# Rescheduling the gate transposes, the combine matmuls and the prompt residuals inside the MoE expert-block loop

A Trainium2 kernel in raw Bass, reviewed for correctness before it was run.

## The reference

~~~python
import math
import jax, jax.numpy as jnp
from jax import lax
import numpy as np
D_MODEL = 1024
BATCH = 1
SEQ = 256
DEPTH = 1
DEC_BATCH = 8
DEC_SEQ = 4
PAST_LEN = 2048
PAGE_SIZE = 128
HG_HEADS = 8
HG_DK = 128
HG_DV = 128
HG_DIM = HG_HEADS * HG_DK
HG_CHUNK = 32
SSD_EXPAND = 2
SSD_INNER = SSD_EXPAND * D_MODEL
SSD_HEADDIM = 64
SSD_HEADS = SSD_INNER // SSD_HEADDIM
SSD_GROUPS = 4
SSD_HPG = SSD_HEADS // SSD_GROUPS
SSD_STATE = 128
CONV_K = 4
CONV_DIM = SSD_INNER + 2 * SSD_GROUPS * SSD_STATE
SSD_CHUNK = 64
N_EXPERTS = 32
TOP_K = 4
D_FF = D_MODEL
SWIGLU_LIMIT = 7.0
SWIGLU_ALPHA = 1.702
MOE_BLOCK = 128
ALPHA = (2.0 * DEPTH) ** 0.25
BETA = (8.0 * DEPTH) ** -0.25
LN_EPS = 1e-5
RMS_EPS = 1e-6
IN_SPLITS = (HG_DIM, HG_DIM, HG_DIM, HG_DIM, SSD_INNER, CONV_DIM, SSD_HEADS, D_MODEL, D_MODEL)
N_IN = sum(IN_SPLITS)
kernel_name = 'hgrn2_mamba2_moe_deepnorm_step'
def _split_cols(a, sizes):
    idx = np.cumsum(sizes)[:-1].tolist()
    return jnp.split(a, idx, axis=-1)
def layer_norm(x, g, b):
    xf = x.astype(jnp.float32)
    mu = jnp.mean(xf, axis=-1, keepdims=True)
    var = jnp.mean(jnp.square(xf - mu), axis=-1, keepdims=True)
    return ((xf - mu) * lax.rsqrt(var + LN_EPS) * g + b).astype(x.dtype)
def rms_norm(x, w):
    xf = x.astype(jnp.float32)
    return xf * lax.rsqrt(jnp.mean(xf * xf, axis=-1, keepdims=True) + RMS_EPS) * w
def _to_chunks(a, c):
    b, l = a.shape[:2]
    return jnp.swapaxes(a.reshape((b, l // c, c) + a.shape[2:]), 0, 1)
def _from_chunks(a):
    n, b, c = a.shape[:3]
    return jnp.swapaxes(a, 0, 1).reshape((b, n * c) + a.shape[3:])
def hgrn2_recurrence(q, k, v, log_f, s0):
    c = math.gcd(q.shape[1], HG_CHUNK)
    causal = jnp.tril(jnp.ones((c, c), bool))[None, :, :, None, None]
    def step(s, inp):
        qc, kc, vc, lf = inp
        bcum = jnp.cumsum(lf, axis=1)
        o_inter = jnp.einsum('bthk,bhkv->bthv', qc * jnp.exp(bcum), s)
        decay = jnp.exp(jnp.where(causal, bcum[:, :, None] - bcum[:, None], -jnp.inf))
        scores = jnp.einsum('bthk,btshk->bths', qc, decay * kc[:, None])
        o_intra = jnp.einsum('bths,bshv->bthv', scores, vc)
        blast = bcum[:, -1]
        s_new = jnp.exp(blast)[..., None] * s + jnp.einsum('bshk,bshv->bhkv', kc * jnp.exp(blast[:, None] - bcum), vc)
        return s_new, o_inter + o_intra
    xs = (_to_chunks(q, c), _to_chunks(k, c), _to_chunks(v, c), _to_chunks(log_f, c))
    s_fin, o = lax.scan(step, s0, xs)
    return _from_chunks(o), s_fin
def ssd_recurrence(x, dt, a, bm, cm, h0):
    c = math.gcd(x.shape[1], SSD_CHUNK)
    causal = jnp.tril(jnp.ones((c, c), bool))[None, :, :, None, None]
    def step(h, inp):
        xc, dtc, bc, cc = inp
        acum = jnp.cumsum(dtc * a, axis=1)
        seg = jnp.exp(jnp.where(causal, acum[:, :, None] - acum[:, None], -jnp.inf))
        cb = jnp.einsum('btgn,bsgn->btsg', cc, bc)
        w = cb[..., None] * seg * dtc[:, None]
        y_intra = jnp.einsum('btsgr,bsgrp->btgrp', w, xc)
        y_inter = jnp.einsum('btgn,bgrpn->btgrp', cc, h) * jnp.exp(acum)[..., None]
        alast = acum[:, -1]
        wdec = jnp.exp(alast[:, None] - acum) * dtc
        h_new = jnp.exp(alast)[..., None, None] * h + jnp.einsum('bsgr,bsgn,bsgrp->bgrpn', wdec, bc, xc)
        return h_new, y_intra + y_inter
    xs = (_to_chunks(x, c), _to_chunks(dt, c), _to_chunks(bm, c), _to_chunks(cm, c))
    h_fin, y = lax.scan(step, h0, xs)
    return _from_chunks(y), h_fin
def causal_dwconv(u, prev, w, b):
    L = u.shape[1]
    full = jnp.concatenate([prev.astype(u.dtype), u], axis=1)
    out = b + w[0] * full[:, 0:L]
    for j in range(1, CONV_K):
        out = out + w[j] * full[:, j:j + L]
    return out, full[:, -(CONV_K - 1):]
def mixer_block(x, s_hg, h_ssm, conv_prev, lb, w_in, hg_norm_w, hg_proj, conv_w, conv_b,
                dt_bias, a_log, d_skip, ssd_norm_w, ssd_proj, w_out):
    B, L, _ = x.shape
    f32 = jnp.float32
    q, fr, iv, g, z, xbc, dt, gate_a, gate_b = _split_cols(x @ w_in, IN_SPLITS)
    q = jax.nn.silu(q.astype(f32)).reshape(B, L, HG_HEADS, HG_DK)
    lbh = lb.astype(f32).reshape(HG_HEADS, HG_DK)
    log_f = jnp.logaddexp(jnp.log(lbh), jnp.log1p(-lbh) + jax.nn.log_sigmoid(fr.astype(f32).reshape(B, L, HG_HEADS, HG_DK)))
    k = -jnp.expm1(log_f)
    v = iv.astype(f32).reshape(B, L, HG_HEADS, HG_DV)
    o, s_hg_new = hgrn2_recurrence(q, k, v, log_f, s_hg.astype(f32))
    o = rms_norm(o, hg_norm_w.reshape(HG_HEADS, HG_DV)).reshape(B, L, HG_DIM) * jax.nn.sigmoid(g.astype(f32))
    out_a = o.astype(x.dtype) @ hg_proj
    xbc, conv_new = causal_dwconv(xbc, conv_prev, conv_w, conv_b)
    xbc = jax.nn.silu(xbc.astype(f32))
    xs, bm, cm = _split_cols(xbc, (SSD_INNER, SSD_GROUPS * SSD_STATE, SSD_GROUPS * SSD_STATE))
    xs = xs.reshape(B, L, SSD_GROUPS, SSD_HPG, SSD_HEADDIM)
    bm = bm.reshape(B, L, SSD_GROUPS, SSD_STATE)
    cm = cm.reshape(B, L, SSD_GROUPS, SSD_STATE)
    dt = jax.nn.softplus(dt.astype(f32) + dt_bias).reshape(B, L, SSD_GROUPS, SSD_HPG)
    a = -jnp.exp(a_log.astype(f32)).reshape(SSD_GROUPS, SSD_HPG)
    h0 = h_ssm.astype(f32).reshape(B, SSD_GROUPS, SSD_HPG, SSD_HEADDIM, SSD_STATE)
    y, h_new = ssd_recurrence(xs, dt, a, bm, cm, h0)
    y = y + d_skip.reshape(SSD_GROUPS, SSD_HPG)[..., None] * xs
    y = y.reshape(B, L, SSD_GROUPS, SSD_INNER // SSD_GROUPS) * jax.nn.silu(z.astype(f32)).reshape(B, L, SSD_GROUPS, SSD_INNER // SSD_GROUPS)
    y = rms_norm(y, ssd_norm_w.reshape(SSD_GROUPS, SSD_INNER // SSD_GROUPS)).reshape(B, L, SSD_INNER)
    out_b = y.astype(x.dtype) @ ssd_proj
    merged = jax.nn.sigmoid(gate_a) * out_a + jax.nn.sigmoid(gate_b) * out_b
    h_new = h_new.reshape(B, SSD_HEADS, SSD_HEADDIM, SSD_STATE)
    return merged @ w_out, s_hg_new.astype(s_hg.dtype), h_new.astype(h_ssm.dtype), conv_new
def moe_ffn(x, router_w, router_b, w_gu, b_gu, w_down, b_down):
    B, L, D = x.shape
    T = B * L
    S = T * TOP_K
    f32 = jnp.float32
    xt = x.reshape(T, D)
    logits = (xt @ router_w + router_b).astype(f32)
    top_v, top_e = lax.top_k(logits, TOP_K)
    gates = jax.nn.softmax(top_v, axis=-1)
    e_slot = top_e.reshape(S).astype(jnp.int32)
    tok_slot = jnp.arange(S, dtype=jnp.int32) // TOP_K
    order = jnp.argsort(e_slot)
    e_sorted = e_slot[order]
    counts = jnp.bincount(e_slot, length=N_EXPERTS).astype(jnp.int32)
    start = jnp.cumsum(counts) - counts
    padded = (counts + MOE_BLOCK - 1) // MOE_BLOCK * MOE_BLOCK
    pend = jnp.cumsum(padded)
    pstart = pend - padded
    dest_sorted = (pstart[e_sorted] + jnp.arange(S, dtype=jnp.int32) - start[e_sorted]).astype(jnp.int32)
    dest = jnp.zeros((S,), jnp.int32).at[order].set(dest_sorted)
    n_blocks = (S + N_EXPERTS * (MOE_BLOCK - 1) + MOE_BLOCK - 1) // MOE_BLOCK
    buf = jnp.zeros((n_blocks * MOE_BLOCK, D), x.dtype).at[dest].set(xt[tok_slot])
    block_e = jnp.minimum(jnp.searchsorted(pend, jnp.arange(n_blocks, dtype=jnp.int32) * MOE_BLOCK, side='right'), N_EXPERTS - 1)
    def expert(args):
        xb, e = args
        gu = (xb @ w_gu[e] + b_gu[e]).astype(f32)
        gate, up = jnp.split(gu, 2, axis=-1)
        gate = jnp.minimum(gate, SWIGLU_LIMIT)
        up = jnp.clip(up, -SWIGLU_LIMIT, SWIGLU_LIMIT)
        act = (up + 1.0) * gate * jax.nn.sigmoid(SWIGLU_ALPHA * gate)
        return act.astype(x.dtype) @ w_down[e] + b_down[e]
    out = lax.map(expert, (buf.reshape(n_blocks, MOE_BLOCK, D), block_e))
    y_slot = out.reshape(n_blocks * MOE_BLOCK, D)[dest].reshape(T, TOP_K, D)
    y = jnp.einsum('tk,tkd->td', gates.astype(x.dtype), y_slot)
    return y.reshape(B, L, D)
def trunk(x, s_hg, s_ssm, s_conv, params):
    (hg_lower_bounds, w_in, hg_norm_w, hg_proj, conv_w, conv_b, dt_bias, a_log, d_skip,
     ssd_norm_w, ssd_proj, w_out, ln1_g, ln1_b, router_w, router_b, w_gu, b_gu, w_down, b_down,
     ln2_g, ln2_b) = params
    lb_all = jnp.cumsum(jax.nn.softmax(hg_lower_bounds.astype(jnp.float32), axis=0), axis=0)
    lb_all = lb_all - lb_all[0]
    new_hg, new_ssm, new_conv = [], [], []
    for l in range(DEPTH):
        mix, sh, ss, sc = mixer_block(x, s_hg[l], s_ssm[l], s_conv[l], lb_all[l], w_in[l], hg_norm_w[l], hg_proj[l],
                                      conv_w[l], conv_b[l], dt_bias[l], a_log[l], d_skip[l], ssd_norm_w[l],
                                      ssd_proj[l], w_out[l])
        h = layer_norm(ALPHA * x + mix, ln1_g[l], ln1_b[l])
        x = layer_norm(ALPHA * h + moe_ffn(h, router_w[l], router_b[l], w_gu[l], b_gu[l], w_down[l], b_down[l]),
                       ln2_g[l], ln2_b[l])
        new_hg.append(sh)
        new_ssm.append(ss)
        new_conv.append(sc)
    return x, jnp.stack(new_hg), jnp.stack(new_ssm), jnp.stack(new_conv)
def setup_inputs(seed: int = 0) -> dict:
    key = jax.random.key(seed)
    ks = jax.random.split(key, 32)
    f32 = jnp.float32
    def nrm(i, shape, scale):
        return scale * jax.random.normal(ks[i], shape, f32)
    dt0 = jnp.exp(jax.random.uniform(ks[9], (DEPTH, SSD_HEADS), f32, math.log(1e-3), math.log(1e-1)))
    return {
        'x_prompt': nrm(0, (BATCH, SEQ, D_MODEL), 1.0),
        'x_sample': nrm(1, (DEC_BATCH, DEC_SEQ, D_MODEL), 1.0),
        'state_hgrn': nrm(2, (DEPTH, DEC_BATCH, HG_HEADS, HG_DK, HG_DV), 0.5),
        'state_ssm': nrm(3, (DEPTH, DEC_BATCH, SSD_HEADS, SSD_HEADDIM, SSD_STATE), 0.1),
        'state_conv': nrm(4, (DEPTH, DEC_BATCH, CONV_K - 1, CONV_DIM), 1.0),
        'hg_lower_bounds': nrm(5, (DEPTH, HG_DIM), 0.5),
        'w_in': nrm(6, (DEPTH, D_MODEL, N_IN), D_MODEL ** -0.5),
        'hg_norm_w': 1.0 + nrm(7, (DEPTH, HG_DIM), 0.02),
        'hg_proj': nrm(8, (DEPTH, HG_DIM, D_MODEL), BETA * HG_DIM ** -0.5),
        'conv_w': nrm(10, (DEPTH, CONV_K, CONV_DIM), CONV_K ** -0.5),
        'conv_b': nrm(11, (DEPTH, CONV_DIM), 0.01),
        'dt_bias': dt0 + jnp.log(-jnp.expm1(-dt0)),
        'a_log': jnp.log(jax.random.uniform(ks[12], (DEPTH, SSD_HEADS), f32, 1.0, 16.0)),
        'd_skip': 1.0 + nrm(13, (DEPTH, SSD_HEADS), 0.1),
        'ssd_norm_w': 1.0 + nrm(14, (DEPTH, SSD_INNER), 0.02),
        'ssd_proj': nrm(15, (DEPTH, SSD_INNER, D_MODEL), BETA * SSD_INNER ** -0.5),
        'w_out': nrm(16, (DEPTH, D_MODEL, D_MODEL), BETA * D_MODEL ** -0.5),
        'ln1_g': 1.0 + nrm(17, (DEPTH, D_MODEL), 0.02),
        'ln1_b': nrm(18, (DEPTH, D_MODEL), 0.02),
        'router_w': nrm(19, (DEPTH, D_MODEL, N_EXPERTS), D_MODEL ** -0.5),
        'router_b': nrm(20, (DEPTH, N_EXPERTS), 0.01),
        'w_gu': nrm(21, (DEPTH, N_EXPERTS, D_MODEL, 2 * D_FF), D_MODEL ** -0.5),
        'b_gu': nrm(22, (DEPTH, N_EXPERTS, 2 * D_FF), 0.02),
        'w_down': nrm(23, (DEPTH, N_EXPERTS, D_FF, D_MODEL), BETA * D_FF ** -0.5),
        'b_down': nrm(24, (DEPTH, N_EXPERTS, D_MODEL), 0.02),
        'ln2_g': 1.0 + nrm(25, (DEPTH, D_MODEL), 0.02),
        'ln2_b': nrm(26, (DEPTH, D_MODEL), 0.02),
    }
def reference(x_prompt, x_sample, state_hgrn, state_ssm, state_conv, hg_lower_bounds, w_in, hg_norm_w, hg_proj,
              conv_w, conv_b, dt_bias, a_log, d_skip, ssd_norm_w, ssd_proj, w_out, ln1_g, ln1_b, router_w,
              router_b, w_gu, b_gu, w_down, b_down, ln2_g, ln2_b):
    params = (hg_lower_bounds, w_in, hg_norm_w, hg_proj, conv_w, conv_b, dt_bias, a_log, d_skip,
              ssd_norm_w, ssd_proj, w_out, ln1_g, ln1_b, router_w, router_b, w_gu, b_gu, w_down, b_down,
              ln2_g, ln2_b)
    bp = x_prompt.shape[0]
    zero_hg = jnp.zeros((DEPTH, bp) + state_hgrn.shape[2:], state_hgrn.dtype)
    zero_ssm = jnp.zeros((DEPTH, bp) + state_ssm.shape[2:], state_ssm.dtype)
    zero_conv = jnp.zeros((DEPTH, bp) + state_conv.shape[2:], x_prompt.dtype)
    y_prompt, hg_p, ssm_p, conv_p = trunk(x_prompt, zero_hg, zero_ssm, zero_conv, params)
    y_sample, hg_s, ssm_s, conv_s = trunk(x_sample, state_hgrn, state_ssm, state_conv, params)
    return (y_prompt, y_sample, hg_p, ssm_p, conv_p, hg_s, ssm_s, conv_s)
_drawn_inputs = setup_inputs
def setup_inputs(seed=0):
    import zlib
    import numpy as np
    out = dict(_drawn_inputs(seed))
    spreads = {}
    factors = {'hg_norm_w': 8.0,
     'conv_b': 3.536,
     'ssd_norm_w': 7.013,
     'router_b': 3.629,
     'b_gu': 8.0,
     'b_down': 6.329,
     'ln2_g': 2.781,
     'ln2_b': 2.803}
    for name, (base, spread) in spreads.items():
        noise = np.random.default_rng([zlib.crc32(name.encode()), seed]).standard_normal(out[name].shape)
        drawn = base * np.exp(spread * noise) if base else spread * noise
        out[name] = __import__('jax').numpy.asarray(drawn.astype(out[name].dtype))
    for name, factor in factors.items():
        out[name] = (out[name] * factor).astype(out[name].dtype)
    return out
~~~

## The kernel before

This version passed the check below.

Parts that the change does not touch are left out, as marked.

~~~python
import math
from contextlib import ExitStack, contextmanager
import concourse.bass as bass
from concourse import mybir
F32 = mybir.dt.float32
BF16 = mybir.dt.bfloat16
I32 = mybir.dt.int32
U32 = mybir.dt.uint32
ALU = mybir.AluOpType
ACT = mybir.ActivationFunctionType
AX_X = mybir.AxisListType.X
P = 128
D = 1024
SEQ = 256
NB, NS = 8, 4
T = SEQ + NB * NS
TILES = ((0, 128), (128, 128), (256, 32))
KD = D // P
HH = 8
CH = 32
SH, SP_, SG, SN = 32, 64, 4, 128
INNER = SH * SP_
HPG = SH // SG
GW = INNER // SG
XBC = INNER + 2 * SG * SN
CT = XBC // P
XT_ = INNER // P
CK = 4
E_, TOPK = 32, 4
BLK = 64
RING = 9
NBLK = (T * TOPK + E_ * (BLK - 1)) // BLK
LIMIT, SALPHA = 7.0, 1.702
ALPHA = 2.0 ** 0.25
LN_EPS, RMS_EPS = 1e-5, 1e-6
C_Q, C_F, C_V, C_G, C_Z = 0, D, 2 * D, 3 * D, 4 * D
C_X = C_Z + INNER
C_DT = C_X + XBC
C_GA = C_DT + SH
C_GB = C_GA + D
CW = 512
FROW = 3 + SEQ
CROW = FROW + NB * (CK - 1 + NS)
CO = CROW - (CK - 1)
SC = 416
EXPMAX = 80.0
FMIN = 2.0 ** -62
# ... lines 48 to 57 left out
@contextmanager
def turns(eng, first, end, *counts):
    base = [s.n - first * per for s, per in counts]
    with eng.Fori(first, end) as i:
# ... lines 62 to 66 left out
def build(nc, x_prompt, x_sample, state_hgrn, state_ssm, state_conv, hg_lower_bounds, w_in, hg_norm_w, hg_proj,
# ... lines 68 to 74 left out
    def S(name):
        return ctx.enter_context(nc.semaphore(name))
    projecting = []
    def S1(name):
        projecting.append(nc.alloc_semaphore(name=name))
# ... lines 80 to 82 left out
    with ctx:
        ps = ctx.enter_context(nc.psum_tensor("ps", [P, 8, 512], F32))
# ... lines 85 to 158 left out
        with nc.Block() as block:
# ... lines 160 to 224 left out
            def _(act):
# ... lines 226 to 241 left out
                for c in range(CT + 2):
# ... lines 243 to 247 left out
                    if c == 8:
                        act.wait_ge(s_dtq, 1)
                        a.copy(dtc[:], ps[:, 3, 0:T]).then_inc(s_dtc, 1)
                    if c >= 2:
                        k = c - 2
# ... lines 253 to 258 left out
                for j in range(4):
                    act.wait_ge(s_mt, CT + j + 1)
                    a.copy(eT[:, j, :], ps[:, 4 + j, 0:T]).then_inc(s_me, 1)
            @block.vector
            def _(dve):
# ... lines 264 to 387 left out
        rows_p = nc.dram_tensor("prompt_A_rows", [SH, SC - 32], F32, kind="Internal").ap()
        rows_s = nc.dram_tensor("sample_A_rows", [SH, 32], F32, kind="Internal").ap()
        eA = at("eA", 187.625, [P, 4, 4])
        dsk = at("dsk", 103.25, [P, XT_])
        WB = 4
# ... lines 393 to 398 left out
        NPAIR = SH // 2
# ... lines 400 to 415 left out
        U = [at(f"U{i}", kb, [P, 4, 4, P]) for i, kb in enumerate((144, 52.5))]
# ... lines 417 to 433 left out
        I_Z, I_Q, I_V, I_G, I_GA, I_GB, I_END = 0 + 4, 20, 28, 34, 40, 48, 56
# ... lines 435 to 593 left out
        TAB_N, TAB_F = 64, 65
# ... lines 595 to 626 left out
        MIX = ((2, 0, 0), (0, 0, 1), (2, 1, 2), (0, 1, 3), (1, 0, 0), (1, 1, 1))
        TURN = ((2, 0, 6), (2, 1, 7), (0, 0, 4), (0, 1, 5), (1, 0, 4), (1, 1, 5))
        TURNS = (NBLK - 1) // 6
        SGMAX = 1.0 / (1.0 + math.exp(-SALPHA * LIMIT))
        B_G, B_U, B_X = 2, 3, 5
        B_Y, B_EB, B_GT, B_AT, B_XT = B_X, B_X, B_G, B_U, B_G
        ACC, B_YS = (0, 1, 4, 6), 7
        B_XA, B_XB, B_XTA, B_XTB = 0, 1, 4, 6
        QUARTERS = ((0, 0, B_XTA), (0, 1, B_XTB), (1, 0, B_XTA), (1, 1, B_XTB))
        def last_block(eng):
            return eng.value_load(tab[0:1, TAB_N:TAB_N + 1], min_val=0, max_val=NBLK - 1)
        def expert(eng, b):
            return eng.value_load(tab[0:1, bass.ds(b, 1)], min_val=0, max_val=E_ - 1)
        def six(eng, it, left, body, r=0):
            with eng.If(it * 6 + r < left):
                body(it, r)
# ... lines 643 to 653 left out
        with nc.Block() as block:
            @block.sync
            def _(sp):
# ... lines 657 to 762 left out
                for g in range(RING + 1, 24):
# ... lines 764 to 766 left out
                    piece(e, g % 6, (g - 1) % RING, m_w[(g - 1) % RING])
                def reload(it, r):
                    e = expert(sp, it * 6 + (r + 4))
                    for i in range(6):
                        g = 24 + 6 * r + i
                        sp.wait_ge(m_f, it * 36 + (g - RING + 1))
                        piece(e, i, (g - 1) % RING, m_w[(g - 1) % RING])
                end = last_block(sp)
# ... lines 775 to 862 left out
            def _(act):
# ... lines 864 to 897 left out
                a.activation(dec[:], ps[:, 6, 0:XT_ * NB], ACT.Exp)
                a.copy(ats[:], ps[0:32, 5, 0:T]).then_inc(r_aw, 1)
                act.wait_ge(q_dif, 1)
                for q in range(SG):
# ... lines 902 to 905 left out
                for g in range(SG):
                    act.wait_ge(q_cb, g + 1)
                    a.copy(cbm[:, g, 32:SC], ps[:, g, 32:SC])
                    a.copy(cbm[0:32, g, 0:32], ps[0:32, g, 0:32]).then_inc(q_cm, 1)
                for i in range(2, 4):
                    evacuate(i)
# ... lines 912 to 915 left out
                for j in range(3):
                    act.wait_ge(q_xp, 12 + j + 1)
                    if j < 2:
                        a.copy(btok[:, j, :], ps[:, j, :]).then_inc(q_xa, 1)
                    else:
                        for q in range(SG):
# ... lines 922 to 942 left out
                for i in range(NPAIR + 3):
# ... lines 944 to 962 left out
                    if i >= 3:
                        k = i - 3
                        act.wait_ge(r_z, k + 1)
                        if k % 4 == 0 and k >= 8:
                            act.wait_ge(r_ss, k // 4 - 1)
                        if k % 4 and k > 4:
                            act.wait_ge(r_sa, gathered(k - 4 if k % 4 == 2 else k - 2))
                        elif k == 3:
# ... lines 971 to 990 left out
                for j in range(4):
                    act.wait_ge(h_kt, j + 1)
                    a.copy(kpt[:, j // 2, 512 * (j % 2):512 * (j % 2) + 512], ps[:, j, :]).then_inc(h_kc, 1)
                act.wait_ge(r_rs, SG)
                a.activation(rsb, rsb, ACT.Sqrt).then_inc(r_rt, 1)
                evacuate(I_G)
                act.wait_ge(h_kt, 5)
                a.copy(kps[:].rearrange("p c v -> p (c v)"), ps[:, 2, 0:2 * P]).then_inc(h_kc, 1)
                for q in range(2):
                    act.wait_ge(r_hp, q + 1)
                    a.copy(hp[:, 4 * q:4 * q + 4, :], ps[:, q, :]).then_inc(r_hc, 1)
                for q in range(2, 4):
                    act.wait_ge(r_hp, q + 1)
                    a.copy(hp[:, 4 * q:4 * q + 4, :], ps[:, q, :]).then_inc(r_hc, 1)
                evacuate(I_G + 1)
                evacuate(I_G + 2)
# ... lines 1007 to 1046 left out
                def turned(j):
                    t, n, b = TURN[j]
                    t0, rows = TILES[t]
                    act.wait_ge(t_ht, j + 1)
                    a.copy(hTr[:, 4 * n:4 * n + 4, t0:t0 + rows], ps[:, b, 0:4 * rows].rearrange("p (k s) -> p k s", s=rows)).then_inc(t_hc, 1)
                def root(j):
                    t = (2, 0, 1)[j]
                    act.wait_ge(ln_r, 2 * j + 1)
                    a.activation(var[0:TILES[t][1], t:t + 1], var[0:TILES[t][1], t:t + 1], ACT.Sqrt).then_inc(ln_s, 1)
                def normal(j, t):
                    rows = TILES[t][1]
                    act.wait_ge(ln_r, 2 * j + 2)
                    act.wait_ge(t_ht, (2, 4, 6)[j])
                    outs = (slice(0, P),) if rows == P else (bands[2], bands[1], bands[0])
                    for pr in outs:
                        last = a.activation(xres[pr, t, :], xres[0:rows, t, :], ACT.Identity, scale=var[0:rows, t:t + 1], bias=nmr[0:rows, t:t + 1])
# ... lines 1063 to 1075 left out
                act.wait_ge(t_h, 1)
                a.copy(hp2[:], xres[0:96, 2, :]).then_inc(t_c, 1)
                turned(2)
                root(1)
                turned(3)
                normal(1, 0)
                act.wait_ge(t_r, 1)
                a.copy(hp2[bands[1], :], xres[bands[1], 2, :])
                a.copy(hp2[bands[2], :], xres[bands[2], 2, :]).then_inc(t_c, 1)
                turned(4)
                act.wait_ge(t_r, 2)
                a.copy(hp2[bands[2], :], xres[bands[2], 2, :]).then_inc(t_c, 1)
                act.wait_ge(t_c, 3)
                a.activation(xres[:, 2, :], lnb[:], ACT.Copy, scale=ALPHA).then_inc(t_w, 1)
                turned(5)
                root(2)
                normal(2, 1)
                act.wait_ge(m_x, 1)
                a.copy(xs[:, 0:256], ps[:, B_XA, 0:256]).then_inc(m_xs, 1)
                for j, (h, i, bank) in enumerate(QUARTERS):
                    if j == 0:
                        continue
                    if j == 1:
                        act.wait_ge(m_xt, 2)
                    if j == 2:
                        act.wait_ge(t_x0, 2)
                    for k in range(2):
                        c = P * k + BLK * h
                        last = weighed(ps[:, bank, c:c + BLK], 2 * i + k, h, i)
                    last.then_inc(t_xa if j < 3 else m_xc, 1)
                act.wait_ge(t_e, 1)
                a.activation(gt4[:], gt4[:], ACT.Exp).then_inc(t_ex, 1)
                act.wait_ge(t_tab, 2)
                end = last_block(act)
                def run(b, odd):
                    act.wait_ge(m_u, b + 1)
                    a.activation(sg[:], ps[:, B_G, :], ACT.Sigmoid, scale=SALPHA).then_inc(m_sg, 1)
                    act.wait_ge(m_x, b + 3)
                    a.copy(xs[:], ps[:, B_X, :]).then_inc(m_xs, 1)
                    act.wait_ge(m_gt, b + 1)
                    a.copy(gT[:], ps[:, B_GT, 0:T]).then_inc(m_gc, 1)
                    act.wait_ge(m_at, b + 1)
                    a.copy(aT[:].rearrange("p f h j -> p (f h j)"), ps[:, B_AT, :]).then_inc(m_ac, 1)
                    act.wait_ge(m_xt, b + 3)
                    for f in range(4):
                        for h in range(2):
                            c = BLK * (2 * f + h)
                            last = weighed(ps[:, B_XT, c:c + BLK], f, h, f // 2)
                    last.then_inc(m_xc, 1)
                    act.wait_ge(m_f, b * 6 + 6)
                    half = slice(BLK, 2 * BLK) if odd else slice(0, BLK)
                    for h in range(2):
                        a.copy(ysb[h][half, :], ps[BLK * h:BLK * h + BLK, B_Y, :]).then_inc(m_yc, 1)
                run(0, False)
                run(1, True)
                with act.Fori(0, TURNS) as it:
                    six(act, it, end - 1, lambda it, r: run(it * 6 + (r + 2), r % 2 == 1))
                a.activation(fvar[:, 7:8], ident[:, 0:1], ACT.Sqrt)
                def rooted(j):
                    act.wait_ge(f_r, j + 1)
                    t = (0, 2, 1)[j]
                    a.activation(fvar[:, t:t + 1], fvar[:, t:t + 1], ACT.Sqrt).then_inc(f_q, 1)
                def summed(n):
                    act.wait_ge(f_s, n + 2)
                    a.activation(lnq[:, n - 2, :], ps[:, ACC[n], :], ACT.Copy, scale=-1.0 / D, accum_out=fsum[:, n:n + 1]).then_inc(f_v, 1)
                act.wait_ge(f_s, 3)
                a.activation(junkq[:, 0, :], ps[:, B_YS, 0:256], ACT.Copy, accum_out=fsum[:, 4:5]).then_inc(f_v, 1)
                rooted(0)
                summed(2)
                act.wait_ge(f_m, 1)
                a.copy(mu2[:, 2:3], ps[:, B_Y, 0:1]).then_inc(f_n, 1)
                act.wait_ge(f_n, 1)
                a.activation(junkq[:, 1, :], ps[:, B_YS, 0:256], ACT.Square, bias=mu2[:, 2:3], accum_out=fsq[:, 2:3]).then_inc(f_v, 1)
                summed(3)
                act.wait_ge(f_v, 4)
                a.activation(mu2[:, 1:2], fsum[:, 2:3], ACT.Identity, bias=fsum[:, 3:4]).then_inc(f_c, 1)
                act.wait_ge(f_c, 1)
                for n in (2, 3):
                    a.activation(lnq[:, n, :], ps[:, ACC[n], :], ACT.Square, bias=mu2[:, 1:2], accum_out=fsq[:, n + 1:n + 2]).then_inc(f_v, 1)
                rooted(1)
                rooted(2)
            @block.vector
            def _(dve):
                v = nc.vector
                dstep.on(dve)
                v.tensor_tensor(lb4[:, 0, :], lbv, lbv, ALU.subtract).then_inc(h_lb, 1)
                dstep(v.tensor_scalar(dtv[:], dt[:], 0.0, None, ALU.max))
                dve.wait_ge(q_dt, 2)
                dstep(v.tensor_tensor(dtv[:], dtv[:], dabs[:], ALU.add))
# ... lines 1165 to 1182 left out
                last.then_inc(q_dif, 1)
                v.tensor_scalar(nav[:], av[:], -1.0, None, ALU.mult)
                def turn_state(b):
                    dve.wait_ge(q_h[b % 4], 32 * (b // 4) + 16)
# ... lines 1187 to 1204 left out
                def mask(b):
                    if b >= 2:
                        dve.wait_ge(r_up, b - 1)
                    v.tensor_scalar(bm[b % 2][:], b2[:], bs2[:, b:b + 1], None, ALU.mult).then_inc(r_bm, 1)
                def gather_inter(b):
                    dve.wait_ge(r_in, b + 1)
                    part = ps[:, 0:4, 0:P]
                    whole = yin[:].rearrange("p (j x) -> p j x", j=4)
                    if b == 0:
                        v.tensor_scalar(whole, part, bs2[:, 0:1], None, ALU.mult).then_inc(r_iy, 1)
                    else:
                        dve.wait_ge(r_iy, b)
# ... lines 1217 to 1239 left out
                def keys():
                    dstep(v.tensor_scalar(kT[:], eT[:], -1.0, 1.0, ALU.mult, ALU.add))
                    v.tensor_scalar(eT[:], eT[:], FMIN, None, ALU.max).then_inc(h_f, 1)
                def chunk_marks():
                    for x, at32, at4 in ((mid, CH // 2 - 1, 1), (lst, CH - 1, NS - 1)):
# ... lines 1245 to 1251 left out
                def q_exponents():
                    dve.wait_ge(h_ek, 1)
                    v.tensor_scalar(bT[:], bT[:], EXPMAX, None, ALU.min).then_inc(h_eq, 1)
                    dstep(v.tensor_tensor(dl[:], lst[:], mid[:], ALU.subtract))
                    v.tensor_tensor(gate[:, :, 0:7], dl[:, :, 0:7], mid[:, :, 1:8], ALU.add).then_inc(h_xe, 1)
# ... lines 1257 to 1458 left out
                def pieces(rows):
                    if rows == P:
                        return ((slice(0, P), slice(0, CW), slice(0, CW)),)
                    return tuple((bands[r], slice(0, P), slice(P * r, P * r + P)) for r in range(4))
                def evict(j):
                    t, n, b = MIX[j]
# ... lines 1465 to 1472 left out
                def variance(t):
                    rows = TILES[t][1]
                    dstep(v.bn_aggr(mv[0:rows, t, :], bst[0:rows, t, :, :]))
                    v.tensor_scalar(var[0:rows, t:t + 1], mv[0:rows, t, 1:2], LN_EPS, None, ALU.add).then_inc(ln_r, 1)
                    dstep(v.tensor_scalar(nmu[0:rows, t:t + 1], mv[0:rows, t, 0:1], -1.0, None, ALU.mult))
                def scales(j, t):
                    rows = TILES[t][1]
                    one = slice(t, t + 1)
                    dve.wait_ge(ln_s, j + 1)
                    dstep(v.reciprocal(var[0:rows, one], var[0:rows, one]))
# ... lines 1483 to 1506 left out
                def sample_residual(c):
                    cols = slice(256 * c, 256 * c + 256)
                    y = yq[bands[c], :]
                    dstep(v.tensor_tensor(y, xres[0:32, 2, cols], w5[0:32, 256 * c + 256:256 * c + 512], ALU.mult))
                    dstep(v.scalar_tensor_tensor(y, lnb[bands[c], cols], ALPHA, y, ALU.mult, ALU.add))
                both = (slice(0, CW), slice(CW, D))
                dve.wait_ge(g_xr, 48)
                evict(0)
# ... lines 1515 to 1549 left out
                                           lnT2[:, k, 4 + 2 * h + i:5 + 2 * h + i], ALU.mult, ALU.add)
                last.then_inc(t_x0, 1)
                dstep(v.tensor_tensor_scan(blocks[:, 1:1 + 5 * E_], ones[:, 0:1].broadcast_to([P, 5 * E_]), nb5[:].rearrange("p e j -> p (e j)"), 0.0,
                                           ALU.mult, ALU.add))
                before = blocks[:, 0:5 * E_].rearrange("p (e j) -> p e j", j=5)[:, :, 0]
                through = blocks[:, 1:1 + 5 * E_].rearrange("p (e j) -> p e j", j=5)[:, :, 4]
                dstep(v.tensor_scalar(lg[:, 0, :], through, prow[:, 0:1], None, ALU.is_le))
                v.tensor_reduce(ebc[:], lg[:, 0, :], AX_X, ALU.add).then_inc(t_eb, 1)
                dstep(v.scalar_tensor_tensor(dest[:], before.unsqueeze(1).broadcast_to([P, 3, E_]), float(BLK),
                                             ps[:, 7, 0:96].rearrange("p (t e) -> p t e", e=E_), ALU.mult, ALU.add))
                dstep(v.tensor_tensor(dest[:], dest[:], msk[:], ALU.mult))
                dve.wait_ge(t_tb, 1)
                v.tensor_scalar(tab[0:1, 0:64], ps[0:1, B_EB, 0:64], float(E_ - 1), None, ALU.min).then_inc(t_tab, 1)
                v.tensor_scalar(tab[0:1, TAB_N:TAB_N + 1], blocks[0:1, 5 * E_:5 * E_ + 1], -1.0, None, ALU.add).then_inc(t_tab, 1)
                v.tensor_tensor(tab[0:1, TAB_F:TAB_F + 1], ps[0:1, B_EB, 1:2], ecol[0:1, 1:2], ALU.not_equal).then_inc(t_tab, 1)
                def residual(t, c):
                    cols, a_cols = slice(256 * c, 256 * c + 256), slice(256 * (c % 2), 256 * (c % 2) + 256)
                    w, b = w5[:, 256 * c + 256:256 * c + 512], xres[:, 2, cols]
                    y = ysb[1][:, a_cols] if t == 0 else w
                    dstep(v.tensor_tensor(y, xres[:, t, cols], w, ALU.mult))
                    v.tensor_tensor(ps[:, ACC[2 * t + c // 2], a_cols], y, b, ALU.add)
                def tokens(e):
                    dstep(v.tensor_scalar(dsel[:].unsqueeze(2), dest[:, :, bass.ds(e, 1)], boff[:, 0:1], None, ALU.subtract))
                    dstep(v.tensor_tensor(psel[:], jcol[:].unsqueeze(1).broadcast_to([P, 3, BLK]), dsel[:].unsqueeze(2).broadcast_to([P, 3, BLK]),
                                          ALU.is_equal))
                    v.tensor_copy(pselb[:], psel[0:96, 2, :]).then_inc(m_p, 1)
                def run(b, odd, start=None):
                    e = expert(dve, b)
                    dve.wait_ge(m_p, b + 3)
                    if start != 0:
                        dve.wait_ge(m_f, b * 6 - 1)
                    if not odd:
                        dstep(v.memset(gsel[:, :, 1, :], 0.0))
                    v.tensor_tensor(gsel[:, :, 1 if odd else 0, :], psel[:], gm[:, :, bass.ds(e, 1)].broadcast_to([P, 3, BLK]), ALU.mult).then_inc(m_g, 1)
                    v.tensor_copy(esel[:], id3[:, bass.ds(e, 1)].broadcast_to([96, BLK])).then_inc(m_g, 1)
                    dstep(v.tensor_scalar(boff[:], boff[:], float(BLK), None, ALU.add))
                    dve.wait_ge(m_x, b + 2)
                    dve.wait_ge(m_g, b * 2 + 2)
                    tokens(expert(dve, b + 1))
                    if start is not None:
                        dve.wait_ge(m_op, start + 1)
                        for c in range(4):
                            residual(start, c)
                        if start == 1:
                            v.tensor_copy(ps[:, B_YS, 0:256], yq[:])
                    dve.wait_ge(m_sg, b * 2 + 1)
                    dstep(v.tensor_scalar(sg[:], sg[:], SGMAX, None, ALU.min))
                    v.scalar_tensor_tensor(sg[:], ps[:, B_G, :], LIMIT, sg[:], ALU.min, ALU.mult).then_inc(m_sg, 1)
                    dve.wait_ge(m_f, b * 6 + 4)
                    dstep(v.tensor_scalar(up[:], ps[:, B_U, :], LIMIT + 1.0, 1.0 - LIMIT, ALU.min, ALU.max))
                    v.tensor_tensor(up[:], sg[:], up[:], ALU.mult).then_inc(m_a, 1)
                dve.wait_ge(t_tab, 2)
                end = last_block(dve)
                v.tensor_tensor(gt4[:], mx8[:, :, 0:TOPK], mx8[:, :, 0:1].broadcast_to([P, 3, TOPK]), ALU.subtract).then_inc(t_e, 1)
                dve.wait_ge(t_ex, 1)
                dstep(v.tensor_reduce(gsum[:], gt4[:], AX_X, ALU.add))
                dstep(v.reciprocal(gsum[:], gsum[:]))
                dstep(v.tensor_tensor(gt4[:], gt4[:], gsum[:].unsqueeze(2).broadcast_to([P, 3, TOPK]), ALU.mult))
                for t, (_, rows) in enumerate(TILES):
                    chosen(t)
                    dstep(v.tensor_tensor(eg[0:rows], eg[0:rows], gt4[0:rows, t, :].unsqueeze(2).broadcast_to([rows, TOPK, E_]), ALU.mult))
                    last = v.tensor_reduce(gm[0:rows, t, :], eg[0:rows].rearrange("p k e -> p e k"), AX_X, ALU.add)
                    dstep(last) if t < 2 else last.then_inc(t_ex, 1)
                dve.wait_ge(t_ex, 2)
                dve.wait_ge(t_w, 2)
                run(0, False, 0)
                run(1, True, 1)
                with turns(dve, 0, TURNS, (dstep, 33)) as it:
                    six(dve, it, end - 1, lambda it, r: run(it * 6 + (r + 2), r % 2 == 1))
                lstep.on(dve)
                def weigh2(n):
                    if n >= 2:
                        dve.wait_ge(f_v, n + 3)
                    t, cols = n // 2, both[n % 2]
                    return v.scalar_tensor_tensor(yout[t][:, cols], ps[:, ACC[n], :], mu2[:, t:t + 1], lnw2[:, cols], ALU.add, ALU.mult)
                def inverse(j, t):
                    dve.wait_ge(f_q, j + 1)
# ... lines 1627 to 1630 left out
                for n in range(2):
                    dve.wait_ge(f_s, n + 1)
                    lstep(v.bn_stats(bst2[:, n, :], ps[:, ACC[n], :]))
                lstep(v.bn_aggr(mv2[:], bst2[:]))
                v.tensor_scalar(fvar[:, 0:1], mv2[:, 1:2], LN_EPS, None, ALU.add).then_inc(f_r, 1)
                lstep(v.tensor_scalar(mu2[:, 0:1], mv2[:, 0:1], -1.0, None, ALU.mult))
                dve.wait_ge(g_ln, 16 * 12)
                weigh2(0)
# ... lines 1639 to 1641 left out
                dve.wait_ge(f_v, 3)
                lstep(v.scalar_tensor_tensor(yqo[:], ps[:, B_YS, 0:256], mu2[:, 2:3], lnw4[:], ALU.add, ALU.mult))
                dve.wait_ge(f_m, 2)
                v.tensor_scalar(fvar[:, 2:3], ps[:, B_Y, 1:2], -1.0, LN_EPS, ALU.mult, ALU.add).then_inc(f_r, 1)
# ... lines 1646 to 1656 left out
            def _(pe):
                m = nc.tensor
                def bank_free(i):
# ... lines 1660 to 1664 left out
                    return 7 - i % 2
                halves = (slice(0, 64), slice(64, 128))
                def project(i, split=False):
                    c = 1 + i // 4 if i < I_V else 12 + (i - I_GA) // 4
# ... lines 1669 to 1672 left out
                    for k in range(KD):
                        for h in halves if split else (slice(0, P),):
                            last = m.matmul(ps[h, b, 0:T], ring[c % 2][:, k, n * P + h.start:n * P + h.stop], xT[:, k, :],
                                            start=(k == 0), stop=(k == KD - 1))
                    last.then_inc(q_z, 1)
                def rows_of(c, t, first=True, final=True, split=False):
                    i = I_V + 3 * (c - 8) + t
                    if t == 0 and first:
                        pe.wait_ge(*weights_of(c))
                    b = bank_free(i) if first else 7 if i < I_G else 7 - i % 2
                    t0, rows = TILES[t]
                    for k in range(0 if first else KD // 2, KD if final else KD // 2):
                        if rows == P:
                            for h in halves if split else (slice(0, P),):
                                last = m.matmul(ps[h, b, :], xT[:, k, t0 + h.start:t0 + h.stop], ring[c % 2][:, k, :], start=(k == 0), stop=(k == KD - 1))
                        else:
# ... lines 1689 to 1759 left out
                def squares_of(g, split=False):
                    if g > 0:
                        pe.wait_ge(r_rs, g)
                    pe.wait_ge(r_sa, 3 * g + 3)
                    for h in halves if split else (slice(0, P),):
                        last = m.matmul(ps[h, 6, 0:T], ones[:, h], sqa[g % 2][:], start=True, stop=True)
                    last.then_inc(r_ss, 1)
# ... lines 1767 to 2039 left out
                for o in (32, 96):
                    m.matmul(ps[:, 7, o:o + 32], onesb[:], msk[:, 0, :], start=False, stop=False)
                half = [slice(0, BLK), slice(BLK, 2 * BLK)]
                def first_rows(t, banks):
                    for i, bank in banks:
# ... lines 2045 to 2050 left out
                def warm(n, bank):
                    for _ in range(n):
                        m.matmul(ps[:, bank, :], onesb[0:96, :], bg3[:, 0:CW], start=True, stop=True)
                def opened(banks, cols):
                    for bank in banks:
                        last = m.matmul(ps[:, bank, cols], bg3[:, 0:P], bg3[:, cols], start=True, stop=False)
# ... lines 2057 to 2074 left out
                warm(1, 2)
                def gather(*ts):
                    for t in ts:
                        for h in range(2):
                            c = slice(CW * h, CW * h + CW)
                            sel, rows = (pselb[:], hp2[:, c]) if t == 2 else (psel[:, t, :], xres[:, t, c])
                            last = m.matmul(ps[half[h], B_X, :], sel, rows, start=(t == 2), stop=(t == 1))
# ... lines 2082 to 2088 left out
                    last.then_inc(m_xt, 1)
                def turn_a():
                    src = up[:].rearrange("q (p k) -> q k p", k=4)
                    for f in range(4):
                        last = m.transpose(ps[:, B_AT, f * P:(f + 1) * P], src[:, f, :], ident[:])
                    last.then_inc(m_at, 1)
                def turn_g():
                    for t, (t0, rows) in enumerate(TILES):
                        last = m.transpose(ps[:, B_GT, t0:t0 + rows], gsel[0:rows, t, :, :].rearrange("p h j -> p (h j)"), ident[0:rows, 0:rows])
                    last.then_inc(m_gt, 1)
                def samples(stop):
                    for q in range(4):
                        last = m.matmul(ps[32 * q:32 * q + 32, B_YS, 0:256], gT[:, SEQ:T],
                                        ysb[q // 2][:, 256 * (q % 2):256 * (q % 2) + 256], start=False, stop=stop)
                    return last
                def prompt(j, stop):
                    t = j // 2
                    return m.matmul(ps[:, ACC[j], :], gT[:, t * P:(t + 1) * P], ysb[j % 2][:], start=False, stop=stop)
                def run(b, turn0, first, odd, places=None, head=False):
                    if not head:
                        pe.wait_ge(m_xc, b + 1)
                    for i in range(6):
                        if head and i < 4:
                            pe.wait_ge(*((t_x0, 2), (t_xa, 1), (t_xa, 2), (m_xc, 1))[i])
                        n, loaded = (first + i) % RING, turn0 * 64 + 16 * ((first + i) // RING + 1)
                        if places is not None:
                            n, loaded = places[i], 16 if i < 4 else 32
                        if i == 1 and not odd and not head:
                            pe.wait_ge(m_gc, b)
                            pe.wait_ge(m_yc, b * 2)
                            for j in range(4):
                                prompt(j, False)
                            samples(False)
                        if i == (2 if odd else 3):
                            if odd:
                                pe.wait_ge(m_yc, b * 2)
                            pe.wait_ge(m_p, b + 4)
                            gather(2, 0)
                            if head:
                                opened(ACC[2:4], slice(0, CW))
                                opened((B_YS,), slice(0, 256)).then_inc(m_op, 1)
                        if i == 3:
                            pe.wait_ge(m_g, b * 2 + 2)
                            for bank, col in ((B_G, 0), (B_U, D)):
                                for h in range(2):
                                    m.matmul(ps[half[h], bank, :], esel[:], bg3[:, col + CW * h:col + CW * h + CW], start=False, stop=False)
                        if i == 4:
                            gather(1)
                            pe.wait_ge(m_sg, b * 2 + 2)
                            turn_g()
                            pe.wait_ge(m_a, b + 1)
                            turn_a()
                            pe.wait_ge(m_gc, b + 1)
                            pe.wait_ge(m_xs, b + 2)
                            turn_x()
                            for h in range(2):
                                m.matmul(ps[half[h], B_Y, :], esel[:], bd3[:, CW * h:CW * h + CW], start=True, stop=False)
                            pe.wait_ge(m_ac, b + 1)
                        pe.wait_ge(m_w[n], loaded)
                        if i == 3:
                            for k in range(2):
                                for h in range(2):
                                    last = m.matmul(ps[half[h], B_G, :], xe[:, 2 + k, 1, :], wgu[n][:, k, CW * h:CW * h + CW], start=False, stop=(k == 1))
                            last.then_inc(m_u, 1)
                            for k in range(2):
                                for h in range(2):
                                    last = m.matmul(ps[half[h], B_U, :], xe[:, 2 + k, 1, :], wgu[n][:, k, D + CW * h:D + CW * h + CW], start=False, stop=(k == 1))
                            last.then_inc(m_f, 1)
                            continue
                        if i < 3:
                            for k in range(2):
                                f, hx = 2 * (i % 2) + k, i // 2
                                for bank, col in ((B_G, 0), (B_U, D)):
                                    for h in range(2):
                                        last = m.matmul(ps[half[h], bank, :], xe[:, f, hx, :],
                                                        wgu[n][:, k, col + CW * h:col + CW * h + CW], start=(i == 0 and k == 0), stop=False)
                                if head and i == 0 and k == 0:
                                    pe.wait_ge(t_eb, 1)
                                    m.matmul(ps[0:1, B_EB, 0:64], ebc[0:64, 0:1], ident[0:64, 0:64], start=True, stop=True).then_inc(t_tb, 1)
                        else:
                            for k in range(4):
                                for h in range(2):
                                    last = m.matmul(ps[half[h], B_Y, :], aT[:, k, i - 4, :], wdn[n][:, k, CW * h:CW * h + CW],
                                                    start=False, stop=(i == 5 and k == 3))
                        last.then_inc(m_f, 1)
                pe.wait_ge(m_xs, 1)
                turn_x(range(0, 2), B_XTA)
                pe.wait_ge(t_x0, 1)
                turn_x(range(2, 4), B_XTB)
                opened(ACC[0:2], slice(0, CW)).then_inc(m_op, 1)
                run(0, 0, 0, False, head=True)
                pe.wait_ge(m_ok, 1)
                run(1, 0, 6, True, (6, 7, 8, 9, 0, 1))
                end = last_block(pe)
                with pe.Fori(0, TURNS) as it:
                    six(pe, it, end - 1, lambda it, r: run(it * 6 + (r + 2), it, 11 + 6 * r, r % 2 == 1))
                pe.wait_ge(m_gc, end + 1)
                pe.wait_ge(m_yc, end * 2 + 1)
                prompt(0, True).then_inc(f_s, 1)
                pe.wait_ge(m_yc, end * 2 + 2)
                prompt(1, True).then_inc(f_s, 1)
                samples(True).then_inc(f_s, 1)
                prompt(2, True).then_inc(f_s, 1)
                pe.wait_ge(f_k, 1)
                pe.wait_ge(f_v, 1)
                m.matmul(ps[:, B_Y, 0:1], selq[:], fsum[:, 4:5], start=True, stop=True).then_inc(f_m, 1)
                prompt(3, True).then_inc(f_s, 1)
                pe.wait_ge(f_v, 3)
                m.matmul(ps[:, B_Y, 1:2], selq[:], fsq[:, 2:3], start=True, stop=True).then_inc(f_m, 1)
_INS = ["x_prompt", "x_sample", "state_hgrn", "state_ssm", "state_conv", "hg_lower_bounds", "w_in", "hg_norm_w",
        "hg_proj", "conv_w", "conv_b", "dt_bias", "a_log", "d_skip", "ssd_norm_w", "ssd_proj", "w_out", "ln1_g",
        "ln1_b", "router_w", "router_b", "w_gu", "b_gu", "w_down", "b_down", "ln2_g", "ln2_b"]
_OUTS = [(1, SEQ, D), (NB, NS, D), (1, 1, HH, P, P), (1, 1, SH, SP_, SN), (1, 1, CK - 1, XBC),
         (1, NB, HH, P, P), (1, NB, SH, SP_, SN), (1, NB, CK - 1, XBC)]
def kernel(**inputs):
# ... lines 2204 to 2208 left out
    for name in _INS:
        a = _np.ascontiguousarray(inputs[name])
        arrays[f"in_{name}"] = a
        args.append(nc.dram_tensor(f"in_{name}", a.shape, mybir.dt.from_np(a.dtype), kind="ExternalInput").ap())
    for i, shape in enumerate(_OUTS):
        args.append(nc.dram_tensor(f"out_{i}", shape, F32, kind="ExternalOutput").ap())
# ... lines 2215 to 2218 left out
~~~

## The change

The change shortens the critical path of each even expert block. The combine matmuls for the preceding pair of blocks move from the second weight piece to just before the last one, where the PE would otherwise wait. The gate transpose and its ScalarE evacuation move behind them, so `gT` stays intact until the combine has read it. The second half of the residual seeding, with its bank opening, moves to the end of block 1, off the path that feeds the SwiGLU.

~~~diff
--- before.py
+++ after.py
@@ -1106,31 +1106,36 @@
                 act.wait_ge(t_e, 1)
                 a.activation(gt4[:], gt4[:], ACT.Exp).then_inc(t_ex, 1)
                 act.wait_ge(t_tab, 2)
                 end = last_block(act)
-                def run(b, odd):
+                def gates(b):
+                    act.wait_ge(m_gt, b + 1)
+                    a.copy(gT[:], ps[:, B_GT, 0:T]).then_inc(m_gc, 1)
+                def run(b, odd, late=False):
                     act.wait_ge(m_u, b + 1)
                     a.activation(sg[:], ps[:, B_G, :], ACT.Sigmoid, scale=SALPHA).then_inc(m_sg, 1)
                     act.wait_ge(m_x, b + 3)
                     a.copy(xs[:], ps[:, B_X, :]).then_inc(m_xs, 1)
-                    act.wait_ge(m_gt, b + 1)
-                    a.copy(gT[:], ps[:, B_GT, 0:T]).then_inc(m_gc, 1)
+                    if not late:
+                        gates(b)
                     act.wait_ge(m_at, b + 1)
                     a.copy(aT[:].rearrange("p f h j -> p (f h j)"), ps[:, B_AT, :]).then_inc(m_ac, 1)
                     act.wait_ge(m_xt, b + 3)
                     for f in range(4):
                         for h in range(2):
                             c = BLK * (2 * f + h)
                             last = weighed(ps[:, B_XT, c:c + BLK], f, h, f // 2)
                     last.then_inc(m_xc, 1)
+                    if late:
+                        gates(b)
                     act.wait_ge(m_f, b * 6 + 6)
                     half = slice(BLK, 2 * BLK) if odd else slice(0, BLK)
                     for h in range(2):
                         a.copy(ysb[h][half, :], ps[BLK * h:BLK * h + BLK, B_Y, :]).then_inc(m_yc, 1)
                 run(0, False)
                 run(1, True)
                 with act.Fori(0, TURNS) as it:
-                    six(act, it, end - 1, lambda it, r: run(it * 6 + (r + 2), r % 2 == 1))
+                    six(act, it, end - 1, lambda it, r: run(it * 6 + (r + 2), r % 2 == 1, r % 2 == 0))
                 a.activation(fvar[:, 7:8], ident[:, 0:1], ACT.Sqrt)
                 def rooted(j):
                     act.wait_ge(f_r, j + 1)
                     t = (0, 2, 1)[j]
@@ -1567,8 +1572,12 @@
                     w, b = w5[:, 256 * c + 256:256 * c + 512], xres[:, 2, cols]
                     y = ysb[1][:, a_cols] if t == 0 else w
                     dstep(v.tensor_tensor(y, xres[:, t, cols], w, ALU.mult))
                     v.tensor_tensor(ps[:, ACC[2 * t + c // 2], a_cols], y, b, ALU.add)
+                def residuals(t):
+                    dve.wait_ge(m_op, t + 1)
+                    for c in range(4):
+                        residual(t, c)
                 def tokens(e):
                     dstep(v.tensor_scalar(dsel[:].unsqueeze(2), dest[:, :, bass.ds(e, 1)], boff[:, 0:1], None, ALU.subtract))
                     dstep(v.tensor_tensor(psel[:], jcol[:].unsqueeze(1).broadcast_to([P, 3, BLK]), dsel[:].unsqueeze(2).broadcast_to([P, 3, BLK]),
                                           ALU.is_equal))
@@ -1585,20 +1594,19 @@
                     dstep(v.tensor_scalar(boff[:], boff[:], float(BLK), None, ALU.add))
                     dve.wait_ge(m_x, b + 2)
                     dve.wait_ge(m_g, b * 2 + 2)
                     tokens(expert(dve, b + 1))
-                    if start is not None:
-                        dve.wait_ge(m_op, start + 1)
-                        for c in range(4):
-                            residual(start, c)
-                        if start == 1:
-                            v.tensor_copy(ps[:, B_YS, 0:256], yq[:])
+                    if start == 0:
+                        residuals(0)
                     dve.wait_ge(m_sg, b * 2 + 1)
                     dstep(v.tensor_scalar(sg[:], sg[:], SGMAX, None, ALU.min))
                     v.scalar_tensor_tensor(sg[:], ps[:, B_G, :], LIMIT, sg[:], ALU.min, ALU.mult).then_inc(m_sg, 1)
                     dve.wait_ge(m_f, b * 6 + 4)
                     dstep(v.tensor_scalar(up[:], ps[:, B_U, :], LIMIT + 1.0, 1.0 - LIMIT, ALU.min, ALU.max))
                     v.tensor_tensor(up[:], sg[:], up[:], ALU.mult).then_inc(m_a, 1)
+                    if start == 1:
+                        residuals(1)
+                        v.tensor_copy(ps[:, B_YS, 0:256], yq[:])
                 dve.wait_ge(t_tab, 2)
                 end = last_block(dve)
                 v.tensor_tensor(gt4[:], mx8[:, :, 0:TOPK], mx8[:, :, 0:1].broadcast_to([P, 3, TOPK]), ALU.subtract).then_inc(t_e, 1)
                 dve.wait_ge(t_ex, 1)
@@ -2106,45 +2114,51 @@
                     return m.matmul(ps[:, ACC[j], :], gT[:, t * P:(t + 1) * P], ysb[j % 2][:], start=False, stop=stop)
                 def run(b, turn0, first, odd, places=None, head=False):
                     if not head:
                         pe.wait_ge(m_xc, b + 1)
+                        if odd:
+                            pe.wait_ge(m_gc, b)
                     for i in range(6):
                         if head and i < 4:
                             pe.wait_ge(*((t_x0, 2), (t_xa, 1), (t_xa, 2), (m_xc, 1))[i])
                         n, loaded = (first + i) % RING, turn0 * 64 + 16 * ((first + i) // RING + 1)
                         if places is not None:
                             n, loaded = places[i], 16 if i < 4 else 32
-                        if i == 1 and not odd and not head:
-                            pe.wait_ge(m_gc, b)
-                            pe.wait_ge(m_yc, b * 2)
-                            for j in range(4):
-                                prompt(j, False)
-                            samples(False)
                         if i == (2 if odd else 3):
-                            if odd:
+                            if not head:
                                 pe.wait_ge(m_yc, b * 2)
                             pe.wait_ge(m_p, b + 4)
-                            gather(2, 0)
-                            if head:
-                                opened(ACC[2:4], slice(0, CW))
-                                opened((B_YS,), slice(0, 256)).then_inc(m_op, 1)
+                            gather(*((2, 0) if odd or head else (2,)))
                         if i == 3:
                             pe.wait_ge(m_g, b * 2 + 2)
                             for bank, col in ((B_G, 0), (B_U, D)):
                                 for h in range(2):
                                     m.matmul(ps[half[h], bank, :], esel[:], bg3[:, col + CW * h:col + CW * h + CW], start=False, stop=False)
                         if i == 4:
-                            gather(1)
+                            late = not odd and not head
+                            gather(*((0, 1) if late else (1,)))
                             pe.wait_ge(m_sg, b * 2 + 2)
-                            turn_g()
+                            if not late:
+                                turn_g()
                             pe.wait_ge(m_a, b + 1)
                             turn_a()
-                            pe.wait_ge(m_gc, b + 1)
+                            if not late:
+                                pe.wait_ge(m_gc, b + 1)
                             pe.wait_ge(m_xs, b + 2)
                             turn_x()
                             for h in range(2):
                                 m.matmul(ps[half[h], B_Y, :], esel[:], bd3[:, CW * h:CW * h + CW], start=True, stop=False)
                             pe.wait_ge(m_ac, b + 1)
+                        if i == 5 and late:
+                            pe.wait_ge(m_gc, b)
+                            for j in range(4):
+                                prompt(j, False)
+                            samples(False)
+                            pe.wait_ge(m_xc, b + 2)
+                            turn_g()
+                        if i == 5 and places is not None:
+                            opened(ACC[2:4], slice(0, CW))
+                            opened((B_YS,), slice(0, 256)).then_inc(m_op, 1)
                         pe.wait_ge(m_w[n], loaded)
                         if i == 3:
                             for k in range(2):
                                 for h in range(2):
~~~

## The check

The check is the build for the chip, then a run in the instruction-level simulator with its race detector on. The run must end, and the outputs must be finite and agree with the reference within bounds. The ways it can end:

A. it passes
B. a data race: two accesses to the same memory (SBUF, PSUM or DRAM) that nothing orders, a PSUM bank conflict among them
C. a semaphore race: a wait that different increments can meet, or an increment or clear that is not ordered with a wait and can change what the wait sees
D. deadlock or hang: instructions wait on each other for ever, whether the build finds the cycle, the simulator stops, or the run times out
E. NaN or inf turns up in an output or on the way
F. wrong values: finite, but they differ from the reference by more than the check allows
G. a read of memory that was never written or still holds another tile's data, or an access out of bounds
H. the build refuses the kernel: no space, an operand or instruction that the hardware rules do not allow, or a check of the builder such as low-precision accumulation
I. the chip stops the program with an error

## The review, before the run

Each `run(b)` on the PE raises `m_f` six times, once per weight piece, so it reaches 6b+6. `late` holds for even blocks from 2 on.

**PSUM bank 2 (B_G, B_GT, B_XT).** In a late block `turn_x` writes the bank after `pe.wait_ge(m_sg, b * 2 + 2)`, so both readers of B_G are done. `turn_g` then follows `pe.wait_ge(m_xc, b + 2)`, so ScalarE has drained B_XT. The next odd block rewrites B_G only after the new `if odd: pe.wait_ge(m_gc, b)`. Safe.

**gT.** ScalarE overwrites it after `m_gt >= b+1`. That increment comes from `turn_g`, which follows `prompt` and `samples` on the in-order PE. The final combine waits for `m_gc >= end + 1`. Safe.

**ysb and bank 5.** `pe.wait_ge(m_yc, b * 2)` now precedes the gather in every block but the head, which frees B_Y before B_X is written. It also precedes the combine at i=5. ScalarE rewrites `ysb` only after `m_f >= 6b+6`. Safe.

**psel.** DVE refills it after `m_x >= b+2`. The late `gather(0, 1)` still ends with t=1 inside the same block, so the count holds if the unseen increment belongs to t=1.

**Residuals and ACC banks.** `opened(ACC[2:4])` and the second `m_op` come at i=5 of run(1). DVE waits for them only after raising that block's `m_a`, so there is no cycle. The first accumulation onto banks 4, 6 and 7 is at i=5 of run(2). That follows waits on `m_p`, `m_g` and `m_a`, which DVE raises after the seeding. The `dstep` total before the loop is unchanged. Whether anything unseen reloads `w5` or `yq` early cannot be confirmed.

**Progress.** In a late block ScalarE goes sigmoid, `xs`, `aT`, `xe`, gates, `ysb`. The PE supplies `m_u`, `m_x`, `m_at`, `m_xt`, `m_gt` and the sixth `m_f` in that order. No deadlock is visible.

**gsel: least trustworthy.** `turn_g` reads `gsel[0:rows, t, :, :]`, both halves. DVE fills half 1 for an odd block with `v.tensor_tensor(gsel[:, :, 1 if odd else 0, :], ...)`, guarded by `dve.wait_ge(m_f, b * 6 - 1)`. That count is reached when piece i=4 of block b-1 completes. It protected `gsel` while `turn_g` ran ahead of the i=4 matmuls, but the late `turn_g` runs at i=5.

Take b=3. DVE waits for `m_f >= 17`. PE run(2) starts at 12 and reaches 17 on the last i=4 matmul. The PE then issues four `prompt` matmuls and `samples`, waits for `m_xc >= 4`, and only then transposes `gsel`.

DVE is released at 17 and writes `gsel[:, :, 1, :]` with nothing in between. Its other wait, `m_p >= 6`, counts its own earlier `tokens` call. `m_xc` comes from ScalarE and does not depend on DVE run(3). `m_gt`, which would close the gap, is never awaited by DVE. So the read and the write are unordered, on every even-to-odd step inside the loop. With 1152 slots in blocks of 64 there are at least 18 blocks, so the path certainly executes.

The values probably survive. An even block's `gT` is replaced by the following odd block's full transpose before the combine uses it. It matters only when `end` is even, and then no odd block follows to disturb `gsel`. A final comparison would therefore likely pass, but the race detector should report the unordered pair.

The even-block `memset` of half 1 remains safe, because the preceding odd block still transposes at i=4. `esel` is last read before the i=4 matmuls, so the old count still covers it.

Chances: A 5%, B 88%, C 1%, D 2%, E 0.5%, F 2%, G 0.5%, H 0.5%, I 0.5%.

Forecast: B

## The result

The version failed with a data race.

~~~text
RaceCondition: Single-core race (core 0)
WRITE(gsel_1018) without proper synchronization with prior op READ(gsel_1018) which is PE instruction #2766, but this WRITE is only synchronized with PE instructions through #2757.
Prior Instruction I-7077 :  PE Matmult wait:S[block_transposed_copied]>=R[PE_tmp_7048] out=[dt.float32@ps_set+1024:[[4096, 128], [1, 128]]] in=[dt.float32@ident_49_set:[[128, 128], [1, 128]], dt.float32@gsel_1018_set:[[384, 128], [1, 128]]] start_tensor_calc=True stop_tensor_calc=True is_transpose=True tile_size=(128, 128) tile_position=(0, 0) 
Current Instruction I-3777 : DVE TensorTensor out=[dt.float32@gsel_1018_set+64:[[384, 128], [128, 3], [1, 64]]] in=[dt.float32@psel_1007_set:[[192, 128], [1, 192]], dt.float32@gm_1006_set:R[DVE_tmp_3780][[96, 128], [32, 3], [0, 64]]] op=AluOpType.mult  update:S[block_gates_selected]++1
~~~

## The repair

A later version passed the same check. Against the failing version:

~~~diff
--- before.py
+++ after.py
@@ -1581,18 +1581,20 @@
                     dstep(v.tensor_scalar(dsel[:].unsqueeze(2), dest[:, :, bass.ds(e, 1)], boff[:, 0:1], None, ALU.subtract))
                     dstep(v.tensor_tensor(psel[:], jcol[:].unsqueeze(1).broadcast_to([P, 3, BLK]), dsel[:].unsqueeze(2).broadcast_to([P, 3, BLK]),
                                           ALU.is_equal))
                     v.tensor_copy(pselb[:], psel[0:96, 2, :]).then_inc(m_p, 1)
                 def run(b, odd, start=None):
                     e = expert(dve, b)
                     dve.wait_ge(m_p, b + 3)
                     if start != 0:
                         dve.wait_ge(m_f, b * 6 - 1)
+                    if odd:
+                        dve.wait_ge(m_gt, b)
                     if not odd:
                         dstep(v.memset(gsel[:, :, 1, :], 0.0))
                     v.tensor_tensor(gsel[:, :, 1 if odd else 0, :], psel[:], gm[:, :, bass.ds(e, 1)].broadcast_to([P, 3, BLK]), ALU.mult).then_inc(m_g, 1)
                     v.tensor_copy(esel[:], id3[:, bass.ds(e, 1)].broadcast_to([96, BLK])).then_inc(m_g, 1)
                     dstep(v.tensor_scalar(boff[:], boff[:], float(BLK), None, ALU.add))
                     dve.wait_ge(m_x, b + 2)
                     dve.wait_ge(m_g, b * 2 + 2)
                     tokens(expert(dve, b + 1))
                     if start == 0:
~~~

## Why

The fault is an old wait that no longer covers the read it was there to cover.

An odd block's DVE `run` refills half 1 of `gsel` with `v.tensor_tensor(gsel[:, :, 1 if odd else 0, :], psel[:], ...)`. The only wait on the PE ahead of that write in the same `run` is `dve.wait_ge(m_f, b * 6 - 1)`. The PE raises `m_f` once for each of six weight pieces, so the wait is met when piece i=4 of block b-1 completes. Before the change, `turn_g()` ran at the head of i=4, ahead of that increment. PE order therefore placed the transposes, which read `gsel`, before the DVE write.

The change moves `turn_g()` for late blocks (even, not the head) into `if i == 5 and late:`. There it follows the i=4 increment, four `prompt` matmuls, four `samples` matmuls and `pe.wait_ge(m_xc, b + 2)`. That wait is for ScalarE's evacuation of B_XT, which needs nothing from the next DVE block. With b=3, DVE is released at `m_f` = 12 + 5 = 17 while the transposes of block 2 are still ahead.

The tool text matches:
- The prior read is a PE transpose into `ps_set+1024`, which is 2 × 512, bank 2, `B_GT`. It reads 128 columns from the start of `gsel`: t=0, both halves.
- Its wait, `S[block_transposed_copied]` against a register, fits the moved `pe.wait_ge(m_xc, b + 2)` inside the loop.
- The write starts at `gsel_1018_set+64`, which is half 1, covers three token tiles and raises `block_gates_selected`, which fits `then_inc(m_g, 1)`.
- The write is ordered through PE #2757 and the read is #2766. If #2757 is the last i=4 matmul, four `prompt` and four `samples` matmuls occupy #2758 to #2765, and the first transpose is #2766.

The repair adds `if odd:` and `dve.wait_ge(m_gt, b)` ahead of the write. `turn_g` raises `m_gt` once per block on its last transpose, so `m_gt >= b` means that block b-1 has finished all three reads. This is a real order between read and write, not a silenced check.

It adds no cycle. The transposes of block b-1 need `m_xc`, `m_gc` and earlier PE work, none of which depends on DVE's block b. In block 1 the new wait is redundant, because block 0 still transposes at i=4. Even blocks need no such wait: the preceding odd block transposes at i=4, before the old count is reached.

The repair changes nothing else. The new ScalarE order, the later combine, and the moved `residuals(1)` and `opened` calls all stay in the version that passed. Those moves are not the missing order.

One thing is not settled. No run shows whether the failing version's final values would have agreed with the reference.

## On a chip

On a chip the even block's transpose could pick up the next block's gates in half 1, and the Trainium skill's "Trainium Architecture — The Big Picture" calls unsynchronised access by independent engines a real hazard. By the lines shown, that transpose result is replaced by the odd block's full transpose before `prompt` or `samples` reads `gT`, and an even last block has no odd block after it to disturb `gsel`, so wrong outputs look unlikely. This rests on the code alone; no chip run is shown.

## The review in hindsight

The review was right in both letter and place. The step that decided it was asking where the old count is reached relative to the moved reader: "It protected `gsel` while `turn_g` ran ahead of the i=4 matmuls, but the late `turn_g` runs at i=5." It then put in numbers, 17 on the last i=4 matmul, and checked DVE's other wait, which is met by DVE's own earlier `tokens` call. It also named `m_gt` as the semaphore that would close the gap, and that is the one the repair uses.

Its list of work in between, "four `prompt` matmuls and `samples`", agrees with the distance from #2757 to #2766. Its remark that the path "certainly executes" holds: 288 tokens × 4 = 1152 slots in blocks of 64 need at least 18 blocks. Its view that the final values would probably survive is supported by the code shown, but no run tests it.

It left one `psel` count conditional on an increment in an omitted line, which was the proper treatment. The repaired version passed with that part unchanged.

## What to carry to other kernels

When a read is moved later within an engine's stream, list every writer of the buffer it reads and find the semaphore count on which each writer relied. A progress count such as "piece 5 of 6 done" covers only what is issued before that increment, so a reader moved past it loses that protection although neither the wait nor the writer changed. Make the writer wait on the increment attached to the reader itself, here the last transpose. A later overwrite that hides the result does not satisfy a race detector.
